# A change to a kernel

A Trainium2 kernel in raw Bass for eight cores. Each change is traced through the code before it is run; then its result is given, and at the end why.

## The inputs

From the reference program:

~~~python
D_MODEL = 1024
BATCH = 8
SEQ = 2048
DEPTH = 2
SG_WIDTH = D_MODEL // 2
SG_CHUNK = 128
SG_GROUPS = 4
CV_WIDTH = D_MODEL // 2
CV_KERNEL = 31
HEAD_DIM = 64
N_Q_HEADS = D_MODEL // 2 // HEAD_DIM
N_KV_HEADS = N_Q_HEADS // 4
Q_WIDTH = N_Q_HEADS * HEAD_DIM
KV_WIDTH = N_KV_HEADS * HEAD_DIM
WINDOW = 128
ROPE_THETA = 10000.0
SC_WIDTH = D_MODEL // 2
SC_KERNEL = 3
N_BRANCH = 4
BRANCH_WIDTH = D_MODEL // 2
D_FF = -(-8 * D_MODEL // (3 * 256)) * 256
EPS = 1e-6
_PROJ_WIDTHS = (2 * SG_WIDTH, 2 * CV_WIDTH, Q_WIDTH, KV_WIDTH, KV_WIDTH, 3 * SC_WIDTH, N_BRANCH * D_MODEL)
PROJ_WIDTH = sum(_PROJ_WIDTHS)
PROJ_SPLITS = tuple(sum(_PROJ_WIDTHS[:i + 1]) for i in range(len(_PROJ_WIDTHS) - 1))
kernel_name = "hybrid_gated_four_mixer_block"
def setup_inputs(seed: int = 0) -> dict:
    key = jax.random.key(seed)
    ks = jax.random.split(key, 24)
    f32 = jnp.float32
    nrm = lambda k, shape, scale: jax.random.normal(k, shape, f32) * scale
    gain = lambda k, shape: 1.0 + 0.02 * jax.random.normal(k, shape, f32)
    return {
        "x": nrm(ks[0], (BATCH, SEQ, D_MODEL), 1.0),
        "norm_mix": gain(ks[1], (DEPTH, D_MODEL)),
        "w_in": nrm(ks[2], (DEPTH, D_MODEL, PROJ_WIDTH), D_MODEL ** -0.5),
        "sg_ln_g": gain(ks[3], (DEPTH, SG_WIDTH)),
        "sg_ln_b": nrm(ks[4], (DEPTH, SG_WIDTH), 0.02),
        "sg_w": nrm(ks[5], (DEPTH, SG_GROUPS, SG_CHUNK, SG_CHUNK), SG_CHUNK ** -0.5),
        "sg_b": 1.0 + nrm(ks[6], (DEPTH, SG_GROUPS, SG_CHUNK), 0.1),
        "cv_w": nrm(ks[7], (DEPTH, CV_KERNEL, CV_WIDTH), CV_KERNEL ** -0.5),
        "cv_b": nrm(ks[8], (DEPTH, CV_WIDTH), 0.02),
        "cv_ln_g": gain(ks[9], (DEPTH, CV_WIDTH)),
        "cv_ln_b": nrm(ks[10], (DEPTH, CV_WIDTH), 0.02),
        "attn_sinks": nrm(ks[11], (DEPTH, N_Q_HEADS), 1.0),
        "sc_w": nrm(ks[12], (DEPTH, SC_KERNEL, SC_WIDTH), SC_KERNEL ** -0.5),
        "w_branch": nrm(ks[13], (DEPTH, N_BRANCH, BRANCH_WIDTH, D_MODEL), BRANCH_WIDTH ** -0.5),
        "w_out": nrm(ks[14], (DEPTH, D_MODEL, D_MODEL), 0.5 * D_MODEL ** -0.5),
        "norm_ffn": gain(ks[15], (DEPTH, D_MODEL)),
        "w_gate_up": nrm(ks[16], (DEPTH, D_MODEL, 2 * D_FF), D_MODEL ** -0.5),
        "w_down": nrm(ks[17], (DEPTH, D_FF, D_MODEL), D_FF ** -0.5),
        "norm_final": gain(ks[18], (D_MODEL,)),
    }
~~~

## The kernel

This version passes the check below. Parts that the changes do not touch are left out, as marked.

~~~python
import contextlib
import itertools
import numpy as np
import concourse.bass as bass
import concourse.mybir as mybir
from concourse.bass_utils import run_bass_kernel_spmd
F32 = mybir.dt.float32
BF16 = mybir.dt.bfloat16
AF = mybir.ActivationFunctionType
ALU = mybir.AluOpType
AX = mybir.AxisListType
_DSZ = {F32: 4, BF16: 2}
D = 1024
S = 2048
NB = 512
HT = 1024
# ... lines 17 to 25 left out
class _Op:
    __slots__ = ("eng", "fn", "waits", "seq", "sig", "dma", "dcnt", "clock")
class Prog:
# ... lines 29 to 32 left out
        self.hist = {}
        self.seq = {e: 0 for e in self.ENGS}
# ... lines 35 to 39 left out
        for (key, lo, hi) in reads:
# ... lines 41 to 43 left out
        for (key, lo, hi) in writes:
# ... lines 45 to 49 left out
        for (key, lo, hi) in reads:
            self.hist.setdefault(key, []).append([lo, hi, idx, False])
        for (key, lo, hi) in writes:
# ... lines 53 to 55 left out
    def add(self, eng, fn, reads=(), writes=(), dma=None):
        rr = []
        ww = []
        for v in reads:
            for (k, lo, hi) in v.regs:
                if k == "ps":
                    ww.append((k, lo // 2048 * 2048, -(-hi // 2048) * 2048))
                else:
                    rr.append((k, lo, hi))
        for v in writes:
            for (k, lo, hi) in v.regs:
                if k == "ps":
                    ww.append((k, lo // 2048 * 2048, -(-hi // 2048) * 2048))
                else:
                    ww.append((k, lo, hi))
        ww = list(dict.fromkeys(ww))
        op = _Op()
        op.eng = eng
        op.fn = fn
        op.dma = dma
        op.sig = False
        idx = len(self.ops)
        self.seq[eng] += 1
        op.seq = self.seq[eng]
        clock = dict(self.last_clock[eng])
        need = {}
        for di in sorted(set(self._deps(rr, ww))):
            d = self.ops[di]
            if d.dma is not None:
                tk = ("dma", d.dma)
                tv = d.dcnt
            else:
                tk = ("eng", d.eng)
                tv = d.seq
                if d.eng == eng:
                    if eng == "pe":
                        continue
                    tv = max(tv, op.seq - 4)
                    if clock.get(tk, 0) >= d.seq:
                        continue
            if clock.get(tk, 0) >= tv:
                continue
            if need.get(tk, 0) < tv:
                need[tk] = tv
            for k, v in d.clock.items():
                if clock.get(k, 0) < v:
                    clock[k] = v
            clock[tk] = max(clock.get(tk, 0), tv)
        op.waits = need
        self.last_clock[eng] = clock
        c2 = dict(clock)
        if dma is not None:
            self.dma_cnt[dma] = self.dma_cnt.get(dma, 0) + 1
            op.dcnt = self.dma_cnt[dma]
            c2[("eng", eng)] = max(c2.get(("eng", eng), 0), op.seq - 1)
        else:
            op.dcnt = 0
            c2[("eng", eng)] = op.seq
        op.clock = c2
        self.ops.append(op)
        self.eng_ops[eng].append(idx)
        self._record(idx, rr, ww)
        return idx
    def emit(self, sems, dma_sems):
        nc = self.nc
        engobj = {"pe": nc.tensor, "act": nc.scalar, "dve": nc.vector, "pool": nc.gpsimd, "sp": nc.sync}
        for op in self.ops:
# ... lines 123 to 135 left out
        for op in self.ops:
# ... lines 137 to 144 left out
            if op.dma is not None:
                ins.then_inc(dma_sems[op.dma], 16)
            elif op.sig:
# ... lines 148 to 180 left out
class Pool:
    def __init__(self, key, base, off, slot, n, name, fifo=False, keep=0):
# ... lines 183 to 187 left out
        self.off = off
# ... lines 189 to 206 left out
    def find(self, tile):
# ... lines 208 to 212 left out
        if k == 1:
            for i in range(self.n):
                if not self.busy[i]:
                    mate = i ^ 1
                    lone = self.key == "ps" and not self.busy[mate]
# ... lines 218 to 227 left out
class Tile:
    count = itertools.count()
    def __init__(self, shape, dtype, key=None, base=None, off=None, pool=None):
        self.shape = tuple(shape)
# ... lines 232 to 242 left out
        self.off = off
        self.full = None
# ... lines 245 to 258 left out
        self.off = off
# ... lines 260 to 266 left out
        self.full = a
    def spans(self, fk):
        rng = []
        for d, k in enumerate(fk):
            if isinstance(k, int):
                rng.append((k, k + 1))
            else:
                lo = 0 if k.start is None else k.start
                hi = self.shape[d] if k.stop is None else k.stop
# ... lines 276 to 285 left out
    def __getitem__(self, key):
        if not isinstance(key, tuple):
            key = (key,)
        fk = tuple(key[1:]) + (slice(None),) * (len(self.shape) - (len(key) - 1))
        return Ref(self, key[0], fk, None)
    def all(self):
        return self[:]
class Ref:
    __slots__ = ("tile", "pk", "fk", "post", "sp")
    def __init__(self, tile, pk, fk, post):
        self.tile = tile
        self.pk = pk
        self.fk = fk
        self.post = post
        self.sp = tile.spans(fk)
    def re(self, fn):
        old = self.post
        return Ref(self.tile, self.pk, self.fk, fn if old is None else (lambda a: fn(old(a))))
    @property
    def ap(self):
        a = self.tile.full[(self.pk,) + self.fk]
        return a if self.post is None else self.post(a)
    def lregs(self):
        o = 0 if self.tile.pool is not None else self.tile.off
        return [(self.tile.lkey, o + lo, o + hi) for lo, hi in self.sp]
    @property
    def regs(self):
        return [(self.tile.key, self.tile.off + lo, self.tile.off + hi) for lo, hi in self.sp]
# ... lines 314 to 320 left out
    __slots__ = ("eng", "parts", "cost", "occ", "prio", "when", "idx", "npred", "succ", "tiles", "table", "dma", "nbytes",
                 "reserve", "start", "end")
class Planner:
# ... lines 324 to 326 left out
        self.hist = {}
        self.now = 0.0
    def add(self, eng, parts, cost, occ=None, table=None, dma=None, nbytes=0, reserve=0, shift=0.0):
        t = Task()
        t.eng = eng
        t.parts = parts
# ... lines 333 to 338 left out
        t.dma = dma
        t.nbytes = nbytes
        t.reserve = reserve
# ... lines 342 to 365 left out
        for (key, lo, hi) in rr:
# ... lines 367 to 369 left out
        for (key, lo, hi) in ww:
# ... lines 371 to 373 left out
        for (key, lo, hi) in rr:
            self.hist.setdefault(key, []).append((lo, hi, t.idx, False))
        for (key, lo, hi) in ww:
# ... lines 377 to 387 left out
    def run(self, dma_rate, dma_lat, table_cost, table_slack, ahead):
# ... lines 389 to 400 left out
        seq = itertools.count()
# ... lines 402 to 416 left out
        def pick(e):
# ... lines 418 to 423 left out
            while h and lim:
# ... lines 425 to 432 left out
                sc = c[0]
# ... lines 434 to 443 left out
        while left:
            for e in engs:
                while free[e] <= now + 1e-9:
# ... lines 447 to 449 left out
                    for x in t.tiles:
                        if x.slot is None:
# ... lines 452 to 459 left out
                            x.place(p.base, p.off + s * p.slot)
# ... lines 461 to 466 left out
                    if t.dma is not None:
# ... lines 468 to 473 left out
                    push(events, (t.end, next(seq), t))
# ... lines 475 to 477 left out
            assert nxt, ("stuck", now, left, [(e, [(self.tasks[i].prio, self.tasks[i].parts[0][0]) for _, i in sorted(ready[e])[:3]]) for e in engs])
# ... lines 479 to 485 left out
                    if x.users == 0:
                        for k in range(x.nslots):
                            x.pool.busy[x.slot + k] = False
                            x.pool.free_at[x.slot + k] = now
                for s in t.succ:
                    s.npred -= 1
                    if s.npred == 0:
                        push(ready[s.eng], (s.prio, s.idx))
# ... lines 494 to 500 stand in the diff
    p += list(range(512, 1024))
    p += list(range(0, 512))
    for c in range(4):
        p += list(range(1024 + c * 128, 1024 + (c + 1) * 128))
        p += list(range(1536 + c * 128, 1536 + (c + 1) * 128))
    for j in range(4):
        for hq in (j, 4 + j):
            p += [2048 + hq * 64 + d for d in range(64)]
# ... lines 509 to 514 left out
    for j in range(8):
        for n in FIRST:
# ... lines 517 to 519 left out
    return np.array(p, dtype=np.int64)
WIN_GROUPS = [512] * 5 + [256] + [384] * 12 + [512] * 2
WIN_OFF = [int(x) for x in np.cumsum([0] + WIN_GROUPS[:-1])]
def _rows(w):
    k, n = w.shape
    return w.reshape(k // 128, 128, n).transpose(1, 0, 2)
def _host_layout(inp, layers):
    f = np.float32
    perm = _win_perm()
    win, wbr, wout, wgu, wdn = [], [], [], [], []
    for l in layers:
        wl = inp["w_in"][l][:, perm]
# ... lines 532 to 539 stand in the diff
        for g in range(11):
            cols = []
            for fch in (2 * g, 2 * g + 1):
                cols += list(range(fch * 128, (fch + 1) * 128)) + list(range(DFF + fch * 128, DFF + (fch + 1) * 128))
            gu.append(_rows(inp["w_gate_up"][l][:, cols]).reshape(128, 4096))
        wgu.append(np.concatenate(gu, axis=1))
        wd = inp["w_down"][l]
        wdn.append(np.concatenate([_rows(wd[:, j * 128:(j + 1) * 128]).reshape(128, 2816) for j in range(8)], axis=1))
    st = lambda x: np.ascontiguousarray(np.stack(x)).astype(f)
    small = np.zeros((len(layers), 128, SM_N), f)
    sgw = np.zeros((len(layers), 128, 512), f)
    sgb = np.zeros((len(layers), 128, 512), f)
    for i, l in enumerate(layers):
        small[i, :, SM_NMIX:SM_NMIX + 8] = inp["norm_mix"][l].reshape(8, 128).T
        small[i, :, SM_NFFN:SM_NFFN + 8] = inp["norm_ffn"][l].reshape(8, 128).T
        small[i, :, SM_SGG:SM_SGG + 4] = inp["sg_ln_g"][l].reshape(4, 128).T
        small[i, :, SM_SGB:SM_SGB + 4] = inp["sg_ln_b"][l].reshape(4, 128).T
# ... lines 557 to 563 stand in the diff
        sgb[i] = np.broadcast_to(inp["sg_b"][l].reshape(1, 512), (128, 512))
    consts = np.zeros((128, C_N), f)
    consts[:, C_ID:C_ID + 128] = np.eye(128, dtype=f)
# ... lines 567 to 579 stand in the diff
    rotm[rot_i, m_i] = 1.0
    consts[:, C_ROT:C_ROT + 128] = rotm
    pos = np.arange(S, dtype=f)
    inv_freq = (1.0 / (np.float32(10000.0) ** (np.arange(0, 64, 2, dtype=f) / np.float32(64)))).astype(f)
    ang = (pos[:, None] * inv_freq[None, :]).astype(f)
    cos = np.cos(ang).astype(f)
    sin = np.sin(ang).astype(f)
    d = np.arange(128) % 64
    rope = np.zeros((2, 128, S), f)
    rope[0] = cos[:, d % 32].T
# ... lines 590 to 597 stand in the diff
    def dram(name, shape, kind="ExternalInput"):
        return nc.dram_tensor(name, list(shape), F32, kind=kind).ap()
    x_d = dram("x", [D, S])
    y_d = dram("y", [D, S], "ExternalOutput")
    win_d = dram("win", [nl, 128, 8 * PW])
    wbr_d = dram("wbr", [nl, 128, 8 * 2048])
    wout_d = dram("wout", [nl, 128, 8192])
    wgu_d = dram("wgu", [nl, 128, 11 * 4096])
    wdn_d = dram("wdn", [nl, 128, 8 * 2816])
    small_d = dram("small", [nl, 128, SM_N])
    sgw_d = dram("sgw", [nl, 128, 512])
# ... lines 609 to 614 stand in the diff
    ps = st.enter_context(nc.psum_tensor("psum", [128, 4096], F32))[:]
    PL = Planner()
    cur = [0]
    def fixed(shape, dtype, at=None):
        n = -(-int(np.prod(shape)) * _DSZ[dtype] // 32) * 32
        if at is None:
            at = cur[0]
            cur[0] += n
        assert at + n <= SBN, (at, n)
        return Tile(shape, dtype, "sb", sb, at)
    def pool(slot, n, name, fifo=False, keep=0):
        p = Pool("sb", sb, cur[0], slot, n, name, fifo, keep)
        cur[0] += slot * n
        assert cur[0] <= SBN, (name, cur[0])
# ... lines 629 to 636 stand in the diff
    smalls = [fixed([SM_N], F32) for _ in range(nl)]
    nsinks = [fixed([8], F32) for _ in range(nl)]
    wtril = fixed([4, 128], BF16)
    T1 = fixed([4, 128], F32)
    ast = fixed([6, 32], F32)
    gst = fixed([8, 16], F32)
    phist = fixed([4, 2], F32)
    yhist = fixed([4, 30], BF16)
    xcur = fixed([8, HT], F32)
    cosT = fixed([HT], F32, xcur.off)
    sinT = fixed([HT], F32, xcur.off + 4096)
    vhat = fixed([8, 512], BF16, xcur.off + 16384)
    uT = fixed([4, HT], BF16, xcur.off + 24576)
    XN = [fixed([8, HT], BF16) for _ in range(2)]
    R1 = cur[0]
    gT = fixed([22, HT], BF16)
    yA = fixed([4, HT], BF16, R1)
# ... lines 654 to 670 stand in the diff
    p_pr = pool(2080, 2, "pr", keep=1)
    p_h = pool(1024, 8, "h", keep=2)
    n2 = (SBN - cur[0]) // 2048
    p_f = pool(2048, n2, "f", keep=3)
    print("SBUF bytes used per partition:", cur[0], "f slots", n2)
    p_ps = Pool("ps", ps, 0, 2048, 8, "ps", keep=1)
    def bank(shape=(512,), dtype=F32):
        return Tile(shape, dtype, pool=p_ps)
    def f32t(shape=(512,)):
        return Tile(shape, F32, pool=p_f)
    def bft(shape=(512,)):
        return Tile(shape, BF16, pool=p_h)
    def nel(v):
        return int(np.prod(v.ap.shape[1:])) if v.tile.full is not None else int(np.prod([(
            1 if isinstance(k, int) else ((v.tile.shape[i] if k.stop is None else k.stop) - (k.start or 0))) for i, k in enumerate(v.fk)]))
    def isps(v):
        return v.tile.key == "ps"
    def mmp(o, l, r, start, stop):
        return ((lambda: nc.tensor.matmul(o.ap, lhsT=l.ap, rhs=r.ap, start=start, stop=stop)), [l, r], [o])
    def trp(o, i):
        idv = identb.all()
        return ((lambda: nc.tensor.transpose(out=o.ap, in_=i.ap, identity=idv.ap)), [i, idv], [o])
    def pe(parts, cols, reserve=1, shift=0.0):
        c = sum(max(n, 150) * PE_COL + 0.003 for n in cols)
        PL.add("pe", parts, c + 0.2, c, reserve=reserve, shift=shift)
    TABLE = {AF.Gelu: "gelu", AF.Exp: "exp", AF.Ln: "ln", AF.Sigmoid: "sig", AF.Silu: "silu"}
    def act(o, i, func, bias=None, scale=None, accum=None, shift=0.0):
        rd = [i]
        wr = [o]
        c = 0.19 + nel(i) / 1200
        if bias is not None:
            rd.append(bias)
            c += 0.09
        if isinstance(scale, Ref):
            rd.append(scale)
            c += 0.09
        if accum is not None:
            wr.append(accum)
            c += 0.2
        def go():
            kw = {}
            if bias is not None:
                kw["bias"] = bias.ap
            if scale is not None:
                kw["scale"] = scale.ap if isinstance(scale, Ref) else float(scale)
            if accum is not None:
                kw["accum_out"] = accum.ap
            return nc.scalar.activation(out=o.ap, in_=i.ap, func=func, **kw)
        PL.add("act", [(go, rd, wr)], c, c - 0.07, table=TABLE.get(func), shift=shift)
    def acopy(o, i, shift=0.0):
        c = 0.19 + nel(i) / 1200
        PL.add("act", [((lambda: nc.scalar.copy(out=o.ap, in_=i.ap)), [i], [o])], c, c - 0.07, shift=shift)
    def vec(eng, o, n, mk, rd, rate=1.0, shift=0.0, base=0.16):
        if eng == "pool":
            c = 0.15 + n * 0.0022
        else:
            c = base + n / (960 * rate)
        PL.add(eng, [(mk, rd, [o])], c, c - 0.05, shift=shift)
    def tt(o, a, b, op, eng="dve", shift=0.0):
        eo = nc.vector if eng == "dve" else nc.gpsimd
        vec(eng, o, nel(a), lambda: eo.tensor_tensor(out=o.ap, in0=a.ap, in1=b.ap, op=op), [a, b], shift=shift)
    def ts(o, i, s1, op0, s2=None, op1=None, eng="dve", rate=1.0, shift=0.0):
        eo = nc.vector if eng == "dve" else nc.gpsimd
        rd = [i] + [s for s in (s1, s2) if isinstance(s, Ref)]
        def go():
            a1 = s1.ap if isinstance(s1, Ref) else s1
            a2 = s2.ap if isinstance(s2, Ref) else s2
            if op1 is None:
                return eo.tensor_scalar(out=o.ap, in0=i.ap, scalar1=a1, scalar2=None, op0=op0)
            return eo.tensor_scalar(out=o.ap, in0=i.ap, scalar1=a1, scalar2=a2, op0=op0, op1=op1)
        vec(eng, o, nel(i), go, rd, rate, shift=shift)
    def stt(o, a, sc, b, op0, op1, shift=0.0):
        rd = [a, b] + ([sc] if isinstance(sc, Ref) else [])
        vec("dve", o, nel(a), lambda: nc.vector.scalar_tensor_tensor(
            out=o.ap, in0=a.ap, scalar=(sc.ap if isinstance(sc, Ref) else sc), in1=b.ap, op0=op0, op1=op1), rd,
            shift=shift, base=0.2)
    def cp(eng, o, i, shift=0.0):
        eo = nc.vector if eng == "dve" else nc.gpsimd
        vec(eng, o, nel(i), lambda: eo.tensor_copy(out=o.ap, in_=i.ap), [i], 1.0 if isps(i) else 2.0, shift=shift)
    def mset(o, val, eng="dve"):
        eo = nc.vector if eng == "dve" else nc.gpsimd
        vec(eng, o, nel(o), lambda: eo.memset(o.ap, val), [])
    def dma(eng, o_ap, i_ap, rd, wr, key, nbytes, shift=0.0):
        eo = nc.sync if eng == "sp" else nc.gpsimd
        def go():
            o = o_ap.ap if isinstance(o_ap, Ref) else o_ap
            i = i_ap.ap if isinstance(i_ap, Ref) else i_ap
            return eo.dma_start(out=o, in_=i)
        PL.add(eng, [(go, rd, wr)], 0.1, 0.9 if eng == "pool" else 0.1, dma=key, nbytes=nbytes, shift=shift)
    def load_w(src, n, after=()):
        t = Tile([n], BF16, pool=p_w)
        dma("pool", t.all(), src, list(after), [t.all()], lambda: "w%d" % t.slot, 128 * n * 4, shift=-60.0)
        return t
    def w3(t, off, kc, w):
        def at(k, lo, hi):
            b = off + k * w
            return t[:, b + lo:b + hi]
        return at
    units = []
    def unit(when, fn):
        units.append((when, len(units), fn))
    def group(dst, at, c, rhs, nk=8):
        return [mmp(dst, at(k, c * 128, (c + 1) * 128), rhs(k), k == 0, k == nk - 1) for k in range(nk)]
    def stat_rstd(stat, n_inv, rs=None):
        if rs is None:
            rs = f32t()
        act(rs.all(), stat, AF.Ln, bias=epst.all(), scale=n_inv)
        act(rs.all(), rs.all(), AF.Exp, scale=-0.5)
        return rs
    def setup():
        dma("sp", smalls[0].all(), small_d[0], [], [smalls[0].all()], "small0", 128 * SM_N * 4)
        dma("sp", cstage.all(), consts_d, [], [cstage.all()], "c0", 128 * C_N * 4)
# ... lines 783 to 789 stand in the diff
        mset(mhalf.all(), -0.5)
        mset(epst.all(), EPS)
# ... lines 792 to 798 stand in the diff
        sw = f32t([4, 128])
        sbt = f32t([4, 128])
        sm = smalls[l]
        dma("sp", sw.all().re(lambda a: a.rearrange("p g t -> p (g t)")), sgw_d[l], [], [sw.all()], "sgw%d" % l, 128 * 2048)
        dma("sp", sbt.all().re(lambda a: a.rearrange("p g t -> p (g t)")), sgb_d[l], [], [sbt.all()], "sgb%d" % l, 128 * 2048)
        mk = m01b.all().re(lambda a: a.rearrange("p (o t) -> p o t", o=1).to_broadcast([128, 4, 128]))
        tt(wtril.all(), sw.all(), mk, ALU.mult)
        b = bank()
        pe([mmp(b.all(), onesb.all(), wtril.all().re(lambda a: a.rearrange("p g t -> p (g t)")), True, True)], [512])
        for g in range(4):
            stt(T1[:, g, :], b[:, g * 128:(g + 1) * 128], sm[:, SM_SGB + g:SM_SGB + g + 1], sbt[:, g, :], ALU.mult, ALU.add)
    def norm1_unit(H, b):
        l, h = divmod(H, NH)
        sm = smalls[l]
        t0 = h * HT + b * NB
        xn = XN[H % 2]
        buf = xs0 if H == 0 and b == 1 else xs
        def load():
            step = 2 if H == 0 else 8
            for k in range(0, 8, step):
                src = (x_d if l == 0 else xm_d)[k * 128:(k + step) * 128, t0:t0 + NB].rearrange("(kc p) t -> p kc t", p=128)
                rd = [] if l == 0 else [Mark("xm", (h * 8 + j) * 10, (h * 8 + j) * 10 + 10) for j in range(8)]
                if H == 0 and b == 1:
                    rd = [xs[:, 6:8, :]]
                dma("sp", buf[:, k:k + step, :], src, rd, [buf[:, k:k + step, :]],
                    "xs%d%d" % (b, k) if H == 0 else "xs", 128 * step * NB * 4, shift=-20.0)
        def go():
            stat = bank()
            for k in range(8):
                s = bft()
                act(s.all(), buf[:, k, :], AF.Square)
                pe([mmp(stat.all(), onesb.all(), s.all(), k == 0, k == 7)], [512], reserve=0)
            rs = stat_rstd(stat.all(), 1.0 / D)
            for k in range(8):
                stt(xn[:, k, b * NB:(b + 1) * NB], buf[:, k, :], sm[:, SM_NMIX + k:SM_NMIX + k + 1], rs.all(), ALU.mult, ALU.mult)
        return load, go
    def half(H, T):
        l, h = divmod(H, NH)
        first = (h == 0)
        sm = smalls[l]
        xn = XN[H % 2]
        t0 = h * HT
        W = {}
        def wl(name, src, n, after=()):
            W[name] = load_w(src, n, after)
        def win(g):
            o = WIN_OFF[g] * 8
            return win_d[l][:, o:o + 8 * WIN_GROUPS[g]], 8 * WIN_GROUPS[g]
        def xr(b):
            return lambda k: xn[:, k, b * NB:(b + 1) * NB]
# ... lines 849 to 856 stand in the diff
            dma("sp", sinT.all(), rope_d[1][:, t0:t0 + HT], dep, [sinT.all()], "sin", 128 * HT * 4, shift=-10.0)
        def rope(at, c, b, dst):
            cs = slice(b * NB, (b + 1) * NB)
            q = bank()
            pe(group(q.all(), at, c, xr(b)), [512] * 8, reserve=2)
            qb = bft()
            acopy(qb.all(), q.all())
            r = bank()
            pe([mmp(r.all(), rotb.all(), qb.all(), True, True)], [512], reserve=0, shift=-4.0)
            a = f32t()
            c2 = f32t()
            tt(a.all(), q.all(), cosT[:, cs], ALU.mult)
# ... lines 869 to 877 stand in the diff
            parts = []
            for ti in range(4):
                o = b * NB + ti * 128
                parts += [mmp(p[:, ti, :], xn[:, k, o:o + 128], at(k, 128, 256), k == 0, k == 7) for k in range(8)]
            pe(parts, [128] * 32)
            acopy(V[:, 1 + b * 4:5 + b * 4, :], p.all())
        att = {}
# ... lines 885 to 935 stand in the diff
            pe([mmp(p.all(), xn[:, k, ti * 128:(ti + 1) * 128], at(k, 0, 512), k == 0, k == 7) for k in range(8)], [512] * 8)
            vg = f32t()
            act(vg.all(), p.all(), AF.Gelu)
            g = lambda lo, hi: gst[:, ti, lo:hi]
            vec("dve", g(0, 6), 512, lambda: nc.vector.bn_stats(out=g(0, 6).ap, in_=vg.all().ap), [vg.all()])
            vec("dve", g(6, 8), 8, lambda: nc.vector.bn_aggr(out=g(6, 8).ap, in_=g(0, 6).ap), [g(0, 6)])
            ts(g(8, 9), g(7, 8), EPS, ALU.add)
            PL.add("pool", [((lambda: nc.gpsimd.tensor_tensor(out=g(9, 10).ap, in0=g(8, 9).ap, in1=mhalf.all().ap, op=ALU.pow)),
                             [g(8, 9), mhalf.all()], [g(9, 10)])], 0.55)
            ts(vhat[:, ti, :], vg.all(), g(6, 7), ALU.subtract, g(9, 10), ALU.mult, rate=1.1)
        def u_unit(c, b):
            p = bank()
            pe(group(p.all(), w3(W["u"], 0, 8, 512), c, xr(b)), [512] * 8)
            act(uT[:, c, b * NB:(b + 1) * NB], p.all(), AF.Gelu)
        def mix_unit(g, b):
            p = bank((4, 128))
            pe([mmp(p[:, i, :], vhat[:, b * 4 + i, g * 128:(g + 1) * 128], wtril[:, g, :], True, True) for i in range(4)], [128] * 4)
            gt = f32t([4, 128])
            t1 = T1[:, g:g + 1, :].re(lambda a: a.to_broadcast([128, 4, 128]))
            stt(gt.all(), p.all(), sm[:, SM_SGG + g:SM_SGG + g + 1], t1, ALU.mult, ALU.add)
            tt(yA[:, g, b * NB:(b + 1) * NB], gt.all().re(lambda a: a.rearrange("p a b -> p (a b)")), uT[:, g, b * NB:(b + 1) * NB], ALU.mult, eng="pool")
        def sc_unit(c, b):
            at = w3(W["sc%d" % c], 0, 8, 384)
            pcg, ph, pbg = bank(), bank(), bank()
# ... lines 960 to 962 left out
            acopy(cg.all(), pcg.all())
            pr = Tile([2 + NB], F32, pool=p_pr)
            if first and b == 0:
                mset(pr[:, 0:2], 0.0)
            else:
                cp("dve", pr[:, 0:2], phist[:, c, :])
            tt(pr[:, 2:2 + NB], ph.all(), cg.all(), ALU.mult)
            cp("dve", phist[:, c, :], pr[:, NB:NB + 2])
            ac = f32t()
            wc = lambda k: sm[:, SM_SCW + c * 3 + k:SM_SCW + c * 3 + k + 1]
            act(ac.all(), pr[:, 2:2 + NB], AF.Identity, scale=wc(2))
            pe(group(pbg.all(), at, 2, xr(b)), [512] * 8)
            stt(ac.all(), pr[:, 1:1 + NB], wc(1), ac.all(), ALU.mult, ALU.add)
            stt(ac.all(), pr[:, 0:NB], wc(0), ac.all(), ALU.mult, ALU.add)
            tt(yD[:, c, b * NB:(b + 1) * NB], ac.all(), pbg.all(), ALU.mult)
        def glu_hist():
            if first:
                mset(yglu[:, :, 0:30], 0.0)
            else:
                cp("dve", yglu[:, :, 0:30], yhist.all())
        def glu_unit(c, b):
            at = w3(W["cf%d" % (c // 2)], 0, 8, 512)
# ... lines 985 to 1055 left out
        def load_x(j):
            src = (x_d if l == 0 else xm_d)[j * 128:(j + 1) * 128, t0:t0 + HT]
# ... lines 1058 to 1067 left out
        def wout_unit(j, b):
            p = bank()
            cs = slice(b * NB, (b + 1) * NB)
            pe(group(p.all(), w3(W["o%d" % (j // 4)], 0, 8, 512), j % 4, lambda k: mergedT[:, k, cs]), [512] * 8)
            tt(xcur[:, j, cs], xcur[:, j, cs], p.all(), ALU.add)
            square_acc("f", j, b)
        def norm2_unit(b):
            cs = slice(b * NB, (b + 1) * NB)
            rs = stat_rstd(n2[("f", b)].all(), 1.0 / D)
            for k in range(8):
                stt(xn[:, k, cs], xcur[:, k, cs], sm[:, SM_NFFN + k:SM_NFFN + k + 1], rs.all(), ALU.mult, ALU.mult)
        def up_unit(f, b):
            at = w3(W["gu%d" % (f // 2)], 0, 8, 512)
            pg, pu_ = bank(), bank()
# ... lines 1082 to 1085 left out
            tt(gT[:, f, b * NB:(b + 1) * NB], pu_.all(), sl.all(), ALU.mult)
        def down_unit(j, b):
            p = bank()
            cs = slice(b * NB, (b + 1) * NB)
            w = W["d%d" % j]
            pe([mmp(p.all(), w[:, f * 128:(f + 1) * 128], gT[:, f, cs], f == 0, f == 21) for f in range(22)], [512] * 22)
# ... lines 1092 to 1094 left out
            elif b == 1:
                mk = Mark("xm", (h * 8 + j) * 10, (h * 8 + j) * 10 + 10)
                dma("sp", xm_d[j * 128:(j + 1) * 128, t0:t0 + HT], xcur[:, j, :], [xcur[:, j, :]], [mk], "xst%d" % j, 128 * HT * 4)
        def final_unit(b):
            cs = slice(b * NB, (b + 1) * NB)
            rs = stat_rstd(n2[("y", b)].all(), 1.0 / D)
            for j in range(8):
                stt(xcur[:, j, cs], xcur[:, j, cs], nfin[:, j:j + 1], rs.all(), ALU.mult, ALU.mult)
                dma("sp", y_d[j * 128:(j + 1) * 128, t0 + b * NB:t0 + (b + 1) * NB], xcur[:, j, cs], [xcur[:, j, cs]], [], "y%d%d" % (j, b), 128 * NB * 4)
        q0 = T["qkv"]
        if H:
            for c in range(2):
                unit(q0 - 0.6 + c * 10.3, lambda c=c: wl("sc%d" % c, *win(6 + c)))
                for b in range(2):
                    unit(q0 + c * 10.3 + b * 5.15, lambda c=c, b=b: sc_unit(c, b))
            q0 += 20.6
        else:
            unit(-14.5, glu_hist)
            unit(-60.3, lambda: (wl("cf0", *win(2), after=[xs[:, 4:6, :]]), wl("cf1", *win(3), after=[xs[:, 6:8, :]])))
            for b in range(2):
                for c in range(4):
                    unit(b * 40 + c * 3.45, lambda c=c, b=b: glu_unit(c, b))
# ... lines 1117 to 1123 stand in the diff
        for b in range(2):
            unit(q0 + b * 1.9, lambda b=b: k_unit(b))
            unit(q0 + 4 + b * 2.0, lambda b=b: v_unit(b))
        for b in range(2):
            for j in range(4):
                unit(q0 + 8 + (b * 4 + j) * 1.95, lambda j=j, b=b: q_unit(j, b))
        a0, a1 = q0 + 24, T["merge"]
        step = (T["last"] - 20 - a0) / 16.0
        for t in range(16):
            unit(a0 + t * step, lambda t=t: att_a(t))
            unit(a0 + t * step + 13, lambda t=t: att_b(t))
            unit(a0 + t * step + 18, lambda t=t: att_c(t))
        fill = []
        def put(eqs, fn):
            fill.append((eqs, fn))
        put(0, lambda: wl("gv", *win(0)))
        for ti in range(8):
            put(8, lambda ti=ti: gv_unit(ti))
        put(0, lambda: wl("u", *win(1)))
# ... lines 1143 to 1148 left out
        if H == 0:
            for b in range(2):
                put(8, lambda b=b: cln_unit(b))
        for c in range(2 if H else 0, 4):
            put(0, lambda c=c: wl("sc%d" % c, *win(6 + c)))
            for b in range(2):
                put(24, lambda c=c, b=b: sc_unit(c, b))
        tot = float(sum(e for e, _ in fill))
        cum = 0.0
        for e, fn in fill:
            unit(a0 + (a1 - a0) * cum / tot, fn)
            cum += e
        m0 = T["merge"]
        mj = (T["last"] - m0) / 8.0
        for j in range(8):
            if j % 2 == 0:
                unit(m0 + j * mj - 0.2, lambda j=j: wl("b%d" % (j // 2), wbr_d[l][:, j * 1536:(j + 2) * 1536], 3072))
            unit(m0 + j * mj - 0.1, lambda j=j: wl("g%d" % j, *win(10 + j)))
            for b in range(2):
                unit(m0 + j * mj + b * mj / 2, lambda j=j, b=b: merge_unit(j, b))
        m1 = T["last"]
# ... lines 1170 to 1202 left out
        else:
# ... lines 1204 to 1213 left out
            for b in range(2):
                unit(T["qkv"] + 10 + 4 * b, lambda b=b: cln_unit(b))
        for b in range(2):
            ld, go = norm1_unit(H, b)
            n0 = T["norm"] + b * (22 if H else 45)
            unit(n0 - (0.5 if H or b == 0 else 16), ld)
# ... lines 1220 to 1225 left out
    for H in range(nhalf):
        T = {}
        T["qkv"] = at
        T["merge"] = at + (100 if H else 180)
        T["last"] = T["merge"] + 151
        T["wout"] = T["last"] + 41.2
        T["up"] = T["wout"] + 27.6 + (27.6 if H + 1 < nhalf else 0)
        T["down"] = T["up"] + 152
        at = T["down"] + 76
        T["glu"] = times[H - 1]["wout"] + 27.6 if H else 0
        T["norm"] = times[H - 1]["last"] + 4 if H else -60
        times.append(T)
    for H in range(nhalf):
        if H % NH == 0:
            l = H // NH
            unit(times[H]["qkv"] + (-30 if H else 60), lambda l=l: layer_setup(l))
        half(H, times[H])
    units.sort(key=lambda u: (u[0], u[1]))
    for when, _, fn in units:
        PL.now = when
# ... lines 1246 to 1248 left out
    P = Prog(nc)
    for t in order:
        key = t.dma() if callable(t.dma) else t.dma
        for fn, reads, writes in t.parts:
            P.add(t.eng, fn, reads, writes, key)
    fk = [k for k in P.dma_cnt if k.startswith("y")]
    nw = emit_all(P, nc, final_keys=fk)
    st.close()
    print("ops:", len(P.ops), "waits:", nw, {e: P.seq[e] for e in P.ENGS})
    return nc
def _run(x, lay):
    nc = build_program(2)
# ... lines 1261 to 1267 stand in the diff
def kernel(**inputs):
    inp = {k: np.asarray(v, dtype=np.float32) for k, v in inputs.items()}
    lay = _host_layout(inp, [0, 1])
    res = _run(inp["x"], lay)
    out = np.stack([res.results[b]["y"].T for b in range(8)], axis=0)
    return np.ascontiguousarray(out).astype(np.float32)
~~~

## The check

Each version is built for the chip and then run in the instruction-level simulator with its race detector on. The run must end, and the outputs must be finite and agree with the reference within bounds. A version can fail by a data race, a semaphore race, a deadlock, NaN or inf, wrong values, a read of memory that it has not written, or a refusal by the build. The simulator fills memory that was never written with NaN and refuses most reads of bytes that still belong to an earlier tile.

## Change 1, to the kernel above

~~~diff
--- before.py
+++ after.py
@@ -494,7 +494,7 @@
         self.span = now
         return order
 SM_NMIX, SM_NFFN, SM_SGG, SM_SGB, SM_CVB, SM_CVG, SM_CVLB, SM_SINK, SM_SCW, SM_CVW, SM_N = 0, 8, 16, 20, 24, 28, 32, 36, 44, 56, 180
-C_ID, C_M01, C_AM, C_NF, C_ROT, C_N = 0, 128, 256, 512, 520, 648
+C_ID, C_M01, C_NF, C_ROT, C_N = 0, 128, 256, 264, 392
 FIRST = (0, 3, 1)
 def _win_perm():
     p = []
@@ -532,8 +532,9 @@
         win.append(np.concatenate(
             [_rows(wl[:, o:o + g]).reshape(128, 8 * g) for o, g in zip(WIN_OFF, WIN_GROUPS)], axis=1))
         b = inp["w_branch"][l].transpose(1, 0, 2).reshape(4, 128, 4, 8, 128)
+        heads = inp["w_branch"][l][2].reshape(2, 2, 2, 64, 1024).transpose(0, 2, 1, 3, 4).reshape(4, 128, 8, 128)
         b = b.transpose(1, 3, 0, 2, 4)
-        wbr.append(np.concatenate([b[:, :, :, FIRST].reshape(128, 8 * 1536), b[:, :, :, 2].reshape(128, 8 * 512)], axis=1))
+        wbr.append(np.concatenate([b[:, :, :, FIRST].reshape(128, 8 * 1536), heads.transpose(1, 2, 0, 3).reshape(128, 8 * 512)], axis=1))
         wo = inp["w_out"][l]
         wout.append(np.concatenate([_rows(wo[:, g * 512:(g + 1) * 512]).reshape(128, 4096) for g in range(2)], axis=1))
         gu = []
@@ -557,7 +558,8 @@
         small[i, :, SM_CVB:SM_CVB + 4] = inp["cv_b"][l].reshape(4, 128).T
         small[i, :, SM_CVG:SM_CVG + 4] = inp["cv_ln_g"][l].reshape(4, 128).T
         small[i, :, SM_CVLB:SM_CVLB + 4] = inp["cv_ln_b"][l].reshape(4, 128).T
-        small[i, :, SM_SINK:SM_SINK + 8] = np.broadcast_to(inp["attn_sinks"][l][None, :], (128, 8))
+        sink = inp["attn_sinks"][l].reshape(2, 1, 2, 2)
+        small[i, :, SM_SINK:SM_SINK + 8] = np.repeat(np.broadcast_to(sink, (2, 2, 2, 2)).reshape(8, 2).T, 64, axis=0)
         small[i, :, SM_SCW:SM_SCW + 12] = inp["sc_w"][l].reshape(3, 4, 128).transpose(2, 1, 0).reshape(128, 12)
         small[i, :, SM_CVW:SM_CVW + 124] = inp["cv_w"][l].reshape(31, 4, 128).transpose(2, 1, 0).reshape(128, 124)
         sgw[i] = inp["sg_w"][l].transpose(2, 0, 1).reshape(128, 512)
@@ -567,13 +569,13 @@
     s_i = np.arange(128)[:, None]
     t_i = np.arange(128)[None, :]
     consts[:, C_M01:C_M01 + 128] = (s_i <= t_i).astype(f)
-    am = np.full((128, 256), -30000.0, f)
-    qi = np.arange(128)[:, None]
-    kj = np.arange(256)[None, :]
-    delta = qi + 128 - kj
-    am[(delta >= 0) & (delta < 128)] = 0.0
-    consts[:, C_AM:C_AM + 256] = am
     consts[:, C_NF:C_NF + 8] = inp["norm_final"].reshape(8, 128).T
+    r_i = np.arange(128) % 64
+    c_i = np.arange(64)
+    hot = np.tile((r_i[:, None] == c_i[None, :]).astype(f), (1, 64))
+    band = np.zeros((128, 19, 3, 64), f)
+    band[:, :, 0, :] = np.where(c_i[None, :] <= r_i[:, None], -30000.0, 0.0)[:, None, :]
+    band[:, :, 2, :] = np.where(c_i[None, :] > r_i[:, None], -30000.0, 0.0)[:, None, :]
     m_i = np.arange(128)
     rot_i = (m_i % 64 + 32) % 64 + 64 * (m_i // 64)
     rotm = np.zeros((128, 128), f)
@@ -590,8 +592,8 @@
     sgn = np.where(d < 32, -1.0, 1.0).astype(f)
     rope[1] = sin[:, d % 32].T * sgn[:, None]
     return dict(win=st(win), wbr=st(wbr), wout=st(wout), wgu=st(wgu), wdn=st(wdn), small=small, sgw=sgw, sgb=sgb,
-                consts=consts, rope=rope)
-SBN = 206000
+                consts=consts, rope=rope, hot=hot, band=band.reshape(128, 3648))
+SBN = 212832
 PE_COL = 1.0 / 2400
 def build_program(nl=2):
     nc = bass.Bass("TRN2", target_bir_lowering=False)
@@ -609,6 +611,8 @@
     sgb_d = dram("sgb", [nl, 128, 512])
     consts_d = dram("consts", [128, C_N])
     rope_d = dram("rope", [2, 128, S])
+    hot_d = dram("hot", [128, 4096])
+    band_d = dram("band", [128, 3648])
     xm_d = nc.dram_tensor("xmid", [D, S], F32, kind="Internal").ap()
     st = contextlib.ExitStack()
     sb = st.enter_context(nc.sbuf_tensor("arena", [128, SBN // 4], F32))[:]
@@ -629,8 +633,9 @@
         return p
     identb = fixed([128], BF16)
     onesb = fixed([128], BF16)
-    amb = fixed([256], BF16)
+    khist = fixed([128], BF16)
     rotb = fixed([128], BF16)
+    m01b = fixed([128], BF16)
     nfin = fixed([8], F32)
     mhalf = fixed([1], F32)
     epst = fixed([1], F32)
@@ -654,17 +659,17 @@
     yAt = fixed([4, HT], BF16, R1 + 8192)
     yD = fixed([4, HT], BF16, R1 + 16384)
     mergedT = fixed([8, HT], BF16, R1 + 24576)
-    PU = [fixed([4, 256], BF16, mergedT.off + r * 2048) for r in range(4)]
-    PT = [fixed([1024], BF16, mergedT.off + 8192 + r * 2048) for r in range(4)]
+    PU = [fixed([4, 192], BF16, mergedT.off + r * 1536) for r in range(5)]
+    PT = [fixed([6, 128], BF16, mergedT.off + 7680 + r * 1536) for r in range(5)]
     diag = [fixed([31, 128], BF16, (R1 + 24576, XN[1].off)[i // 2] + i % 2 * 7936) for i in range(4)]
-    kT = fixed([128 + HT], BF16)
     V = fixed([9, 128], BF16)
     yC = fixed([4, HT], BF16)
     XS0 = cur[0]
     yglu = fixed([4, 30 + HT], BF16)
     cacc = [fixed([HT], F32) for _ in range(2)]
     xs = fixed([8, NB], F32, XS0)
-    qT = fixed([4, HT], BF16, XS0)
+    qa = [fixed([2, 16, 2, 64], BF16, XS0 + r * 8192) for r in range(2)]
+    KA = [[fixed([3648], BF16, XN[i].off + r * 7296) for r in range(2)] for i in range(2)]
     xs0 = fixed([8, NB], F32, R1)
     cstage = fixed([C_N], F32, yC.off)
     p_w = pool(8192, 4, "w", True)
@@ -783,7 +788,6 @@
         for l in range(1, nl):
             dma("sp", smalls[l].all(), small_d[l], [], [smalls[l].all()], "small%d" % l, 128 * SM_N * 4)
         cp("dve", identb.all(), cstage[:, C_ID:C_ID + 128])
-        cp("dve", amb.all(), cstage[:, C_AM:C_AM + 256])
         cp("dve", rotb.all(), cstage[:, C_ROT:C_ROT + 128])
         cp("dve", nfin.all(), cstage[:, C_NF:C_NF + 8])
         mset(onesb.all(), 1.0)
@@ -792,7 +796,6 @@
         for l in range(nl):
             ts(nsinks[l].all(), smalls[l][:, SM_SINK:SM_SINK + 8], -1.0, ALU.mult)
     m01 = cstage[:, C_M01:C_M01 + 128]
-    m01b = fixed([128], BF16)
     def setup_m01():
         cp("dve", m01b.all(), m01)
     def layer_setup(l):
@@ -849,8 +852,23 @@
         def hist():
             if first:
                 return
-            cp("pool", kT[:, 0:128], kT[:, HT:HT + 128])
+            put_k(khist[:, 0:128], 0, 2)
             cp("pool", V[:, 0, :], V[:, 8, :])
+        ka = KA[(H + 1) % 2]
+        def fills():
+            for r in range(2):
+                rows = slice(64 - r * 64, 128 - r * 64)
+                for t, d, n in ((qa[r], hot_d, 4096), (ka[r], band_d, 3648)):
+                    to = t[rows]
+                    if len(t.shape) > 1:
+                        to = to.re(lambda a: a.rearrange("p a b g t -> p (a b g t)"))
+                    dma("pool", to, d[rows], [], [t[rows]], "fill%d%d" % (r, n), 64 * n * 4)
+        def put_k(src, b0, nb):
+            for r in range(2):
+                rows = slice(r * 64, r * 64 + 64)
+                o = ka[r][rows, b0 * 192:(b0 + nb) * 192].re(lambda a: a.rearrange("p (b r t) -> p b r t", r=3, t=64))
+                i = Ref(src.tile, rows, src.fk, lambda a: a.rearrange("p (b r t) -> p b r t", r=1, t=64).to_broadcast([64, nb, 3, 64]))
+                vec("dve", o, nb * 192, lambda o=o, i=i: nc.vector.tensor_copy(out=o.ap, in_=i.ap), [i], 2.0)
         def ropes():
             dep = [] if H else [xs0[:, 6:8, :]]
             dma("sp", cosT.all(), rope_d[0][:, t0:t0 + HT], dep, [cosT.all()], "cos", 128 * HT * 4, shift=-10.0)
@@ -869,9 +887,17 @@
             tt(c2.all(), r.all(), sinT[:, cs], ALU.mult)
             tt(dst, a.all(), c2.all(), ALU.add, eng="pool")
         def q_unit(j, b):
-            rope(w3(W["q"], 0, 8, 512), j, b, qT[:, j, b * NB:(b + 1) * NB])
+            qt = bft()
+            rope(w3(W["q"], 0, 8, 512), j, b, qt.all())
+            for k in range(2):
+                rows = slice(k * 64, k * 64 + 64)
+                cp("dve", qa[k][rows, j // 2, b * 8:(b + 1) * 8, j % 2, :], qt[rows].re(lambda a: a.rearrange("p (b t) -> p b t", t=64)))
         def k_unit(b):
-            rope(w3(W["kv"], 0, 8, 256), 0, b, kT[:, 128 + b * NB:128 + (b + 1) * NB])
+            kt = bft()
+            rope(w3(W["kv"], 0, 8, 256), 0, b, kt.all())
+            put_k(kt[:, 0:512], 2 + b * 8, 8)
+            if b == 1:
+                cp("dve", khist.all(), kt[:, 384:512])
         def v_unit(b):
             at = w3(W["kv"], 0, 8, 256)
             p = bank((4, 128))
@@ -885,51 +911,71 @@
         def att_a(t):
             n, hh = divmod(t, 2)
             lone = first and n == 0
-            nkb = 1 if lone else 2
-            nk = nkb * 128
-            k0 = 128 if lone else n * 128
-            sc = bank((1024,))
-            parts = []
-            pr = slice(hh * 64, hh * 64 + 64)
-            for g in range(4):
-                parts.append(mmp(sc[:, g * nk:(g + 1) * nk], qT[pr, g, n * 128:(n + 1) * 128], kT[pr, k0:k0 + nk], True, False))
-                parts.append(mmp(sc[:, g * nk:(g + 1) * nk], identb.all(), amb[:, 256 - nk:256], False, True))
-            pe(parts, [nk] * 8, reserve=2)
-            s3 = sc[:, 0:4 * nk].re(lambda a: a.rearrange("p (g k) -> p g k", g=4))
+            nks = (64, 128) if lone else (192, 192)
             A = lambda lo, hi: ast[:, t % 6, lo:hi]
-            vec("dve", A(0, 4), 4 * nk, lambda: nc.vector.tensor_reduce(out=A(0, 4).ap, in_=s3.ap, axis=AX.X, op=ALU.max), [s3])
+            scs = []
+            for e in range(2):
+                i, nk = n * 2 + e, nks[e]
+                nr = nk // 64
+                sc = bank((2, nk))
+                scs.append(sc)
+                k0 = i * 192 + (3 - nr) * 256
+                kv = ka[hh][:, k0:k0 + nr * 256].re(lambda a, nr=nr: a.rearrange("p (r c) -> p r c", r=nr)[:, :, 0:64])
+                pe([mmp(sc[:, p, :], qa[hh][:, p, i, :, :].re(lambda a: a.rearrange("p g t -> p (g t)")), kv, True, True) for p in range(2)],
+                   [nk] * 2, reserve=1)
+                vec("dve", A(2 * e, 2 * e + 2), 2 * nk, lambda e=e, sc=sc: nc.vector.tensor_reduce(
+                    out=A(2 * e, 2 * e + 2).ap, in_=sc.all().ap, axis=AX.X, op=ALU.max), [sc.all()])
             stt(A(4, 8), A(0, 4), -0.125, nsinks[l][:, hh * 4:hh * 4 + 4], ALU.mult, ALU.min)
             tt(A(12, 16), A(4, 8), sm[:, SM_SINK + hh * 4:SM_SINK + hh * 4 + 4], ALU.add)
-            pu = PU[t % 4]
-            for g in range(4):
-                act(pu[:, g, 0:nk], sc[:, g * nk:(g + 1) * nk], AF.Exp, bias=A(4 + g, 5 + g), scale=0.125, accum=A(8 + g, 9 + g))
+            pu = PU[t % 5]
+            for e in range(2):
+                for p in range(2):
+                    g = e * 2 + p
+                    act(pu[:, g, 0:nks[e]], scs[e][:, p, :], AF.Exp, bias=A(4 + g, 5 + g), scale=0.125, accum=A(8 + g, 9 + g))
             act(A(16, 20), A(12, 16), AF.Exp)
             tt(A(20, 24), A(8, 12), A(16, 20), ALU.add)
             vec("dve", A(24, 28), 32, lambda: nc.vector.reciprocal(out=A(24, 28).ap, in_=A(20, 24).ap), [A(20, 24)])
             for g in range(4):
-                ts(pu[:, g, 0:nk], pu[:, g, 0:nk], A(24 + g, 25 + g), ALU.mult, rate=4.0)
-            att[t] = (n, hh, lone, nkb, nk)
+                ts(pu[:, g, 0:nks[g // 2]], pu[:, g, 0:nks[g // 2]], A(24 + g, 25 + g), ALU.mult, rate=4.0)
+            att[t] = (n, hh, lone)
         def att_b(t):
-            n, hh, lone, nkb, nk = att[t]
-            pu = PU[t % 4]
-            p = bank((1024,), BF16)
-            pe([trp(p[:, (g * nkb + kb) * 128:(g * nkb + kb + 1) * 128], pu[:, g, kb * 128:(kb + 1) * 128])
-                for g in range(4) for kb in range(nkb)], [128] * (4 * nkb), reserve=0)
-            acopy(PT[t % 4][:, 0:4 * nk], p[:, 0:4 * nk])
-        def att_c(t):
-            n, hh, lone, nkb, nk = att[t]
-            pt = PT[t % 4]
-            o = bank((2, 128))
+            n, hh, lone = att[t]
+            pu = PU[t % 5]
+            p = bank((6, 128), BF16)
             parts = []
             for pr in range(2):
-                for gi in range(2):
-                    g = pr * 2 + gi
-                    for kb in range(nkb):
-                        vt = 1 if lone else n + kb
-                        parts.append(mmp(o[gi * 64:gi * 64 + 64, pr, :], V[:, vt, hh * 64:hh * 64 + 64],
-                                         pt[:, (g * nkb + kb) * 128:(g * nkb + kb + 1) * 128], kb == 0, kb == nkb - 1))
+                if not lone:
+                    parts.append(trp(p[:, pr, :], pu[:, pr, 0:128]))
+                    parts.append(trp(p[64:128, 4 + pr, :], pu[:, 2 + pr, 0:64]))
+                parts.append(trp(p[:, 2 + pr, :], pu[:, 2 + pr, 0:128] if lone else pu[:, 2 + pr, 64:192]))
+                parts.append(trp(p[0:64, 4 + pr, :], pu[:, pr, 0:64] if lone else pu[:, pr, 128:192]))
             pe(parts, [128] * len(parts), reserve=0)
-            acopy(yAt[:, hh * 2:hh * 2 + 2, n * 128:(n + 1) * 128], o.all())
+            pt = PT[t % 5]
+            if lone:
+                acopy(pt[:, 2:4, :], p[:, 2:4, :])
+                acopy(pt[0:64, 4:6, :], p[0:64, 4:6, :])
+            else:
+                acopy(pt.all(), p.all())
+        def att_c(t):
+            n, hh, lone = att[t]
+            pt = PT[t % 5]
+            hs = slice(hh * 64, hh * 64 + 64)
+            lo, hi = slice(0, 64), slice(64, 128)
+            for e in range(2):
+                o = bank((2, 64))
+                parts = []
+                for pr in range(2):
+                    rows = slice(pr * 64, pr * 64 + 64)
+                    if lone:
+                        todo = [[(V[lo, 1, hs], pt[lo, 4 + pr, :])], [(V[:, 1, hs], pt[:, 2 + pr, :])]][e]
+                    elif e == 0:
+                        todo = [(V[:, n, hs], pt[:, pr, :]), (V[lo, n + 1, hs], pt[lo, 4 + pr, :])]
+                    else:
+                        todo = [(V[:, n + 1, hs], pt[:, 2 + pr, :]), (V[hi, n, hs], pt[hi, 4 + pr, :])]
+                    for i, (v, x) in enumerate(todo):
+                        parts.append(mmp(o[rows, :, :].re(lambda a: a.rearrange("p g t -> p (g t)")), v, x, i == 0, i + 1 == len(todo)))
+                pe(parts, [128] * len(parts), reserve=0)
+                acopy(yAt[:, hh * 2:hh * 2 + 2, n * 128 + e * 64:n * 128 + e * 64 + 64], o.all())
         def gv_unit(ti):
             at = w3(W["gv"], 0, 8, 512)
             p = bank()
@@ -1117,7 +1163,8 @@
                     unit(b * 40 + 13.8 + c * 6.62, lambda c=c, b=b: conv_pe(c, b))
             unit(80, save_hist)
             q0 += 80
-        unit(T["qkv"] - 0.5, hist)
+        unit(q0 - 0.7, fills)
+        unit(q0 - 0.6, hist)
         unit(T["qkv"] - (0.4 if H else -10), ropes)
         unit(q0 - 0.3, lambda: wl("kv", *win(5)))
         unit(q0 - 0.2, lambda: wl("q", *win(4)))
@@ -1261,7 +1308,7 @@
     in_maps = []
     for b in range(8):
         m = {"x": np.ascontiguousarray(x[b].T)}
-        for k in ("win", "wbr", "wout", "wgu", "wdn", "small", "sgw", "sgb", "consts", "rope"):
+        for k in ("win", "wbr", "wout", "wgu", "wdn", "small", "sgw", "sgb", "consts", "rope", "hot", "band"):
             m[k] = lay[k]
         in_maps.append(m)
     return run_bass_kernel_spmd(nc, in_maps, core_ids=list(range(8)))
~~~

### Trace

1. Hunks in order.
- Constants: `C_AM` goes, `C_N` = 392.
- Host: branch-2 rows of `wbr` and the sink columns are reordered; `hot` [128,4096] and `band` [128,3648] are added. `SBN` = 212832.
- Fixed tiles: `amb`, `kT`, `qT` go; `khist` is added and `m01b` moves up. `PU`/`PT` become five of 1536 B each. `qa` is two tiles of 8192 B at `XS0`, `KA` two tiles of 7296 B in each `XN`.
- Functions: `fills` and `put_k` are new; `hist`, `q_unit`, `k_unit` change.
- `att_a/b/c`: 64-query blocks, single banks.
- Unit times: `fills` at q0-0.7, `hist` at q0-0.6. The input map grows.

2. Space. 224 KiB less 16 KiB is 212992, and the arena takes 212832. `PU`+`PT` = 15360 B inside `mergedT`'s 16384. `KA` = 14592 inside `XN`'s 16384. `qa` = 16384 over `yglu` (8432) plus `cacc` (8192) = 16624. `cstage` is 1568 B in `yC`. The `m01b` move adds nothing, and the f pool takes what remains. All sizes fit.

3. Do key columns hit the right band? Column = block*192 + rel*64. Query block i uses (i,0), (i+1,1), (i+2,2), at i*192 + 0, 256, 512. The code has `k0 = i * 192 + (3 - nr) * 256`, and a stride of 256. Lone i=0: k0=512, block 2 rel 2. Lone i=1: k0=448, block 2 rel 1, then 704, block 3 rel 2. Middle i=8: 1536, 1792, 2048. Last i=15: 2880..3648, read up to 3456. Called from `k_unit`, `put_k` writes blocks 2..17, ending at 3456; the reads end there too, so block 18 is never read. Rel 0 masks c<=r (distance >=128) and rel 2 masks c>r. These match the window.

4. Are both partition halves written? `fills` uses rows 64..127 for r=0 and 0..63 for r=1; `put_k` and `q_unit` write the complement. In a first half, blocks 0 and 1 have no keys, but i=2 starts at block 2. No unwritten byte is read. The cast from F32 to BF16 goes out on the pool queue; the Trainium skill's DMA page allows a cast there only.

5. Scores. `lhsT` is 128 columns (g,t), `rhs` 3x64, output 192 columns; the bank holds 2*192*4 = 1536 B. Each column range has one start/stop matmul, so nothing accumulates across groups. Late lambdas bind `e`, `sc`, `nr` as defaults; `nb` belongs to its own call.

6. Sinks. Column hh*4+e*2+p and partition half gi need head hh*4+2p+gi. `reshape(2, 1, 2, 2)`, broadcast, `.reshape(8, 2).T` and repeat 64 give that.

7. Transposes. For e=0, keys 0:128 are V[n] and 128:192 are the low rows of V[n+1]. For e=1, keys 0:64 are the high rows of V[n] and 64:192 are V[n+1]. Slots 4+pr hold e=0 in partitions 0..63 and e=1 in 64..127, matching `att_c`. Lone writes slots 2,3 and the low half of 4,5, and reads only those. Bf16 transposes never accumulate, by the PSUM page of the Trainium skill.

8. Output. `o[rows]` with pr in partition halves covers distinct quadrants, so the second `start` does not clear the first group's bits. `yAt` holds (hh,gi) in the tile and pr in partitions; `heads` transposes (0,2,1,3,4) to [hh,gi,pr,64]. These agree.

9. `KA` against `XN`. `ka = KA[(H + 1) % 2]` lies in the other `XN`. For H=0 that is `XN[1]`, also home of `diag` 2 and 3. The last `conv_pe` is at 40+13.8+19.86 = 73.66, and `fills` comes later. The next norm writes `XN[1]` after "last", and `att_a` ends before last-20. For H=1, the previous half's up units are done. This overlap holds.

10. `qa` against `yglu`. For H=0 the order is `unit(80, save_hist)`, `q0 += 80`, then `unit(q0 - 0.7, fills)`. The initial `at` is left out; `unit(80, ...)`, `unit(b * 40 + ...)` and the rope load at `T["qkv"] + 10` after the norm at -15 all fit 0. Then q0 = 80 and `fills` is at 79.3, ahead of `save_hist` at 80. Before the change, the first `qT` write was at 88, behind it.

11. Does dependency tracking rescue this? `units.sort` fixes the order in which tasks are added, and `hist` orders a later reader after an earlier overlapping writer. `save_hist` is therefore made to wait for the fill, an ordered read of overwritten bytes. That rules out a race. Its body is left out; `cp("dve", yglu[:, :, 0:30], yhist.all())` in `glu_hist` implies it stores the last 30 columns of `yglu`.

12. Which bytes? `yglu` row c is 2108 B, with tails at 2048..2108, 4156..4216, 6264..6324 and 8372..8432. The first three lie in `qa[0]`, where the fill writes partitions 64..127; the fourth lies in `qa[1]` (from 8192), partitions 0..63. Half of the saved history in every chunk becomes one-hot 0/1 values. It is finite and written, and all these tiles are slices of the one `arena` tensor, so no memory check fires.

13. Effect. Half 1 of layer 0 convolves its first 30 tokens with that history in half of the channels, from token 1024 on. `cv_ln` and later layers carry it onward. Only about 30 of 2048 tokens are hit directly, so a loose whole-tensor bound might miss it.

14. Other halves. For H>0 `cln_unit` runs at qkv+10 and +14, and `fills` at qkv+19.9, so `cacc` is free. The save for those halves is in omitted lines. `khist` is written at k_unit b=1 and read by the next `hist` before being overwritten. Fill keys recur once per half, far apart.

15. Weighing: layout, masks, banks and space all close. The fault met on every schedule is the fill at 79.3 over `yglu` tails that `save_hist` reads at 80. The forecast is finite wrong values. The doubts are the unseen start of `at`, the body of `save_hist`, and the looseness of the bound.

Verdict before the run: it gives wrong values (chance of passing: 38 in 100).

### Result

The version failed with a data race.

~~~text
RaceCondition: Single-core race (core 0)
WRITE(arena) without proper synchronization with prior op READ(arena) which is Pool instruction #50, but this WRITE is only synchronized with Pool instructions through #49.
Prior Instruction I-2146 :  PL TensorTensor out=[dt.float32@arena_set+1888:[[53208, 128], [1, 512]]] in=[dt.float32@arena_set+1888:[[53208, 128], [1, 512]], dt.float32@arena_set+51184:[[53208, 128], [1, 512]]] op=AluOpType.add 
Current Instruction I-2683 : DVE TensorTensor out=[dt.float32@arena_set+51184:[[53208, 128], [1, 512]]] in=[dt.float32@psum_set+3072:[[4096, 128], [1, 512]], dt.bfloat16@arena_set+93664:[[106416, 128], [1, 512]]] op=AluOpType.mult  update:S[s_dve]++1
~~~

## Trying a fix

The DVE write of the f-pool slot at float 51184 follows Pool #50, which reads it while adding into `xcur` at 1888, likely in the merge; only #49 is ordered before it. `Prog.add` drops a wait once `clock` covers the reader. For a DMA, `c2[("eng", eng)] = max(c2.get(("eng", eng), 0), op.seq - 1)` claims that its completion proves every earlier op of the issuing engine complete, though issue proves only what that engine had waited for or drained. A Pool DMA issued after #50 likely passes this on, directly or through PE, and the DVE wait vanishes. The change moves slots and schedule, which likely exposes the claim. The repair removes the claim for every DMA; one wait at this slot would leave the others. The history overwrite of steps 10 to 12 is separate: `save_hist` must precede `fills`.

~~~diff
--- before.py
+++ after.py
@@ -108,5 +108,4 @@
             self.dma_cnt[dma] = self.dma_cnt.get(dma, 0) + 1
             op.dcnt = self.dma_cnt[dma]
-            c2[("eng", eng)] = max(c2.get(("eng", eng), 0), op.seq - 1)
         else:
             op.dcnt = 0
@@ -1162,5 +1161,5 @@
                     unit(b * 40 + c * 3.45, lambda c=c, b=b: glu_unit(c, b))
                     unit(b * 40 + 13.8 + c * 6.62, lambda c=c, b=b: conv_pe(c, b))
-            unit(80, save_hist)
+            unit(79, save_hist)
             q0 += 80
         unit(q0 - 0.7, fills)
~~~

A DMA clock now carries only what its issuer had waited for, so the DVE write keeps its wait for #50. Added waits point at earlier ops only and should not close a cycle. With `save_hist` at 79, the tails of `yglu` are read before the fills at 79.3. The risks are that the dropped wait comes from a left-out line, that more semaphore waits trouble the emission, or that the save in later halves also comes after its fill. Chance of passing: 66 in 100.

The patched version passed the check.

The run confirms that the two hunks together pass; the patched version was not run on a chip. The first cures the race by restoring waits. The second rests on a guess: "`save_hist` must precede `fills`" holds as a fault only if the left-out first `at` is below 0.7, and only if the left-out body of `save_hist` reads those tails of `yglu`. It costs nothing of the change. Where later halves save their history is not printed, so that place stays open.

## Why change 1 failed

The rule that decides the case is that, for the race detector, a DMA's completion proves of its engine's earlier compute only what that engine had waited for or drained at issue. A finished Pool DMA is thus no proof that the Pool compute before it is done. The same line stands in the passing kernel, and no printed line protects it there; likely its schedule left no write relying on the claim alone. Whether on a chip I-2146 could outlast a DMA's roughly 2 µs is not run.

The trace in hindsight. Step 11 holds at most for the pair it names, a reader that waits for the DMA that wrote its bytes: "`hist` orders a later reader after an earlier overlapping writer ... That rules out a race." It rules out no race elsewhere, because `hist` only lists candidate dependencies and the clock test decides which waits survive. No step visited that test or the `op.seq - 1` line, though both are printed. Step 4 checked the new Pool DMAs only for the cast and for which bytes get written. Asking what their completion proves about Pool compute would have exposed the claim.

Steps 10 and 15 made the `yglu` overlap certain from a guessed start of `at`. The byte arithmetic recounts correctly, but `fills` follows the start value while `unit(80, save_hist)` does not, so the order was not established. Steps 12 and 13 state the damage as fact on the same guess. The patched version moves the save to 79 together with the clock repair, so its pass does not show whether the overlap was real or would have broken the bounds.

To carry over. When a change adds DMAs on a compute engine's queue, check what the home-made clock infers from their completion: a finished Pool DMA does not prove that the Pool compute instruction before it has finished, unless Pool had waited for that instruction, or drained, before it issued the DMA.
